# A change to a kernel

A Trainium2 kernel in raw Bass for eight cores. Each change is traced through the code before it is run; then its result is given, and at the end why.

## The inputs

From the reference program:

~~~python
D_MODEL = 2048
BATCH = 8
SEQ = 2048
DEPTH = 1
D_MIX = D_MODEL
A_HEADS = 8
A_HEAD_DIM = D_MIX // 2 // A_HEADS
A_WIDTH = A_HEADS * A_HEAD_DIM
CHUNK = 128
B_WIDTH = D_MIX - A_WIDTH
CONV_W = 3
IN_COLS = 2 * A_WIDTH + 3 * B_WIDTH
N_GROUPS = 4
EXPERTS_PER_GROUP = 8
N_EXPERTS = N_GROUPS * EXPERTS_PER_GROUP
TOP_K = 2
D_EXPERT = D_MODEL // 4
MOE_BLOCK = 128
N_MOD = 6
EPS = 1e-6
def setup_inputs(seed: int = 0) -> dict:
    key = jax.random.key(seed)
    ks = jax.random.split(key, 24)
    f32 = jnp.float32
    nrm = lambda k, shape, sc: jax.random.normal(k, shape, f32) * sc
    L = DEPTH
    return {
        "x": jax.random.normal(ks[0], (BATCH, SEQ, D_MODEL), f32),
        "c": jax.random.normal(ks[1], (BATCH, D_MODEL), f32),
        "w_ada": nrm(ks[2], (L, D_MODEL, N_MOD * D_MODEL), 0.5 * D_MODEL ** -0.5),
        "b_ada": nrm(ks[3], (L, N_MOD * D_MODEL), 0.02),
        "norm1_g": 1.0 + nrm(ks[4], (L, D_MODEL), 0.02),
        "w_in": nrm(ks[5], (L, D_MODEL, IN_COLS), D_MODEL ** -0.5),
        "w_out": nrm(ks[6], (L, D_MIX, D_MODEL), D_MIX ** -0.5),
        "gmlp_w_s": nrm(ks[7], (L, A_HEADS, CHUNK, CHUNK), CHUNK ** -0.5),
        "gmlp_b_s": 1.0 + nrm(ks[8], (L, A_HEADS, CHUNK), 0.02),
        "gmlp_v_gain": 1.0 + nrm(ks[9], (L, A_HEADS, A_HEAD_DIM), 0.02),
        "conv_w": nrm(ks[10], (L, CONV_W, B_WIDTH), CONV_W ** -0.5),
        "conv_b": nrm(ks[11], (L, B_WIDTH), 0.02),
        "norm2_g": 1.0 + nrm(ks[12], (L, D_MODEL), 0.02),
        "w_router_group": nrm(ks[13], (L, D_MODEL, N_GROUPS), D_MODEL ** -0.5),
        "b_router_group": nrm(ks[14], (L, N_GROUPS), 0.01),
        "w_router_expert": nrm(ks[15], (L, D_MODEL, N_EXPERTS), D_MODEL ** -0.5),
        "b_router_expert": nrm(ks[16], (L, N_EXPERTS), 0.01),
        "w_gate_up": nrm(ks[17], (L, N_EXPERTS, D_MODEL, 2 * D_EXPERT), D_MODEL ** -0.5),
        "w_down": nrm(ks[18], (L, N_EXPERTS, D_EXPERT, D_MODEL), D_EXPERT ** -0.5),
        "w_ada_final": nrm(ks[19], (D_MODEL, 2 * D_MODEL), 0.5 * D_MODEL ** -0.5),
        "b_ada_final": nrm(ks[20], (2 * D_MODEL,), 0.02),
        "norm_f_g": 1.0 + nrm(ks[21], (D_MODEL,), 0.02),
    }
~~~

## The kernel

This version passes the check below. Parts that the changes do not touch are left out, as marked.

~~~python
import contextlib
import numpy as np
import concourse.bass as bass
import concourse.mybir as mybir
from concourse.bass_utils import run_bass_kernel_spmd
F32 = mybir.dt.float32
BF16 = mybir.dt.bfloat16
I32 = mybir.dt.int32
AF = mybir.ActivationFunctionType
ALU = mybir.AluOpType
AX = mybir.AxisListType
EPS = 1e-6
BIG = 30000.0
D, S, AW, BW = 2048, 2048, 1024, 1024
NG, EPG, DE, TN = 4, 8, 512, 512
H = AW // 128
NE = NG * EPG
NR = NG + NE
KD = D // 128
NT = S // 128
TPQ = TN // 128
NQ = S // TN
BWC = BW // 128
KE = DE // 128
UT = 256
NU = NE + (2 * S - NE) // UT
NPC = 6
PIECE = KD * 256
NRING = 4
LEAD = 2
NHG = 4
# ... lines 32 to 37 stand in the diff
class Count:
    def __init__(self):
        self.n = 0
    def now(self):
        return self.n
# ... lines 43 to 45 left out
class Plan:
    def __init__(self):
        self.number, self.bank, self.emptied, self.before = {}, {}, {}, {}
# ... lines 49 to 51 left out
    def group(self, key, by):
        g = len(self.number)
        self.number[key] = g + 1
        self.bank[key] = g % 6
        self.before[key] = self.of_bank[g % 6]
        self.n[by] += 1
        self.emptied[key] = (by, self.n[by])
        self.of_bank[g % 6] = key
    def rows(self, place):
# ... lines 61 to 68 stand in the diff
                self.rows(("v", qd, t))
            for h in (2 * qd, 2 * qd + 1):
                for tq in range(NQ):
                    self.group(("u", h, tq), "act")
# ... lines 73 to 93 left out
def row_halves(place):
    part, i, t = place
    if part == "v":
        return {5: (5 * i,), 10: (5 * i + 1,), 15: (5 * i + 2,)}.get(t, ())
    if part == "u":
        return (5 * (i // 2) + 3 + i % 2,) if t == 1 else ()
    return (20 + 7 * (i // 2) + 4 * (i % 2) + t,) if t < 3 or i % 2 == 0 else ()
def build():
    nc = bass.Bass("TRN2", target_bir_lowering=False)
    def din(name, shape, dt=F32):
# ... lines 104 to 110 stand in the diff
    n2g_d = din("norm2_g", [8, 256])
    w_in_d = din("w_in", [40, 128, KD * 128])
    w_out_d = din("w_out", [4, 128, KD * 512])
    wsT_d = din("wsT", [128, H * 128])
    bs_d = din("b_s", [H * 128])
    vg_d = din("v_gain", [128, H])
    cw_d = din("conv_w_pk", [128, 3 * BWC])
    cbias_d = din("conv_b_pk", [128, BWC])
    wr_d = din("wr", [128, KD * NR])
    rb_d = din("rb", [NR])
    wgu_d = din("w_gate_up", [NE, 128, 4, PIECE])
    wdn_d = din("w_down", [NE, 128, 2, PIECE])
    w_adaf_d = din("w_ada_final", [16, 128, KD * 256])
    b_adaf_d = din("b_ada_final", [16, 256])
    nfg_d = din("norm_f_g", [8, 256])
    ident_d = din("ident", [128, 128])
    triu_d = din("triu", [128, 128])
    triu0_d = din("triu0", [128, 128])
    ecst_d = din("ecst", [128, NE])
    rec_d = din("rec", [128, NT * 2 * 4], I32)
    unit_d = din("unit", [128, 2, NU])
    wrow_d = din("wrow", [128, NU * NPC])
    pid_d = din("pid", [128, 2])
# ... lines 134 to 139 left out
    plan = Plan()
    es = contextlib.ExitStack()
    with es:
        def sb(name, shape, dt=F32, stack=es):
            return stack.enter_context(nc.sbuf_tensor(name, list(shape), dt))
        def sem(name):
            return es.enter_context(nc.semaphore(name))
        pe, act, dve, pool, sp = nc.tensor, nc.scalar, nc.vector, nc.gpsimd, nc.sync
        identb = sb("identb", [128, 128], BF16)
        recs = sb("recs", [128, NT, 2, 4], I32)
# ... lines 150 to 153 left out
        rstd = sb("rstd", [128, 3, NT])
        big = sb("big", [128, 32768], BF16)
        thru = sb("thru", [128, 24576], BF16)
        bigf, thruf = big[:].bitcast(F32), thru[:].bitcast(F32)
        stage = [bigf[:, i * PIECE:(i + 1) * PIECE] for i in range(4)] + [thruf[:, i * PIECE:(i + 1) * PIECE] for i in range(2)]
        psT = es.enter_context(nc.psum_tensor("psT", [128, KD * 128], BF16))
        ps = [es.enter_context(nc.psum_tensor(f"ps{i}", [128, 512], F32)) for i in range(6)]
# ... lines 161 to 170 stand in the diff
        row_in, gain_in, row_ready, row_out = (sem(n) for n in ("row_in", "gain_in", "row_ready", "row_out"))
        wout_full, vec_in = [sem(f"wout_full{j}") for j in range(4)], [sem(f"vec_in{j}") for j in range(3)]
        x1_done, h2_ready = sem("x1_done"), sem("h2_ready")
        x1_out, h2_out = [sem(f"x1_out{j}") for j in range(3)], [sem(f"h2_out{j}") for j in range(2)]
        g_shift, g_exp, e_diff, e_exp = sem("g_shift"), sem("g_exp"), sem("e_diff"), sem("e_exp")
        chosen, place_ready, scattered = sem("chosen"), sem("place_ready"), sem("scattered")
        w_pre, w_in_place = sem("w_pre"), [sem(f"w_in_place{j}") for j in range(NPC)]
        gate2_in, hg_clear = sem("gate2_in"), sem("hg_clear")
        tk_full, hg_full = [sem(f"tk_full{j}") for j in range(4)], [sem(f"hg_full{j}") for j in range(NHG)]
        cast_a, cast_d = sem("cast_a"), sem("cast_d")
        htr_done, hgT_a, hgT_b, gu_done = sem("htr_done"), sem("hgT_a"), sem("hgT_b"), sem("gu_done")
        silu_done, act_done, dn_done, y_done = sem("silu_done"), sem("act_done"), sem("dn_done"), sem("y_done")
        y_out = [sem(f"y_out{j}") for j in range(NY)]
        mod_in, yy_full, x1_full = sem("mod_in"), [sem(f"yy_full{j}") for j in range(NEND)], [sem(f"x1_full{j}") for j in range(NEND)]
        pair_done, summed, f_squared, f_meaned, f_rooted, f_ready = (
            sem(n) for n in ("pair_done", "summed", "f_squared", "f_meaned", "f_rooted", "f_ready"))
        out_done = [sem(f"out_done{j}") for j in range(NEND)]
        chained = Count()
        def step(ins):
            return ins._wait_ge(chain, chained.now()).then_inc(chain, chained.up())
# ... lines 191 to 195 left out
        with contextlib.ExitStack() as s2:
            triub = sb("triub", [128, 128], BF16, s2)
            onesb = sb("onesb", [128, 128], BF16, s2)
            ecst = sb("ecst_t", [128, NE], F32, s2)
            unit = sb("unit_t", [128, 2, NU], F32, s2)
            wrow = sb("wrow_t", [128, NU, NPC], F32, s2)
            pid = sb("pid_t", [128, 2], F32, s2)
            cw = sb("cw", [128, 3, BWC], F32, s2)
            cbias = sb("cbias", [128, BWC], F32, s2)
            vgain = sb("vgain", [128, H], F32, s2)
            wrb = sb("wrb", [128, KD, NR], BF16, s2)
            rbb = sb("rbb", [128, NR], F32, s2)
            cact = sb("cact", [128, KD], F32, s2)
            cactb = sb("cactb", [128, KD], BF16, s2)
            bcol = sb("bcol", [128, 2 * KD], F32, s2)
            ncol = sb("ncol", [128, KD], F32, s2)
            mod1 = sb("mod1", [128, 2 * KD], F32, s2)
# ... lines 213 to 223 left out
            h1T = turn[:].rearrange("p (k t) -> p k t", t=S)
            yT = big[:].rearrange("p (k t) -> p k t", t=S)
            late = bigf[:, 8192:]
            wmT = late[:, 0:1024].rearrange("p (h t) -> p h t", t=128)
            bsb = late[:, 1024:2048].rearrange("p (h t) -> p h t", t=128)
            vt = [late[:, 2048 + 256 * j:2304 + 256 * j] for j in range(2)]
            vsq = late[:, 2560:2816]
            vsum, vrt = late[:, 2816:2848], late[:, 2848:2880]
            mk0 = late[:, 2880:3008]
# ... lines 233 to 242 stand in the diff
            cv = [tmp[:, 2056 + 512 * j:2568 + 512 * j] for j in range(2)]
            otmp = tmp[:, 0:1024]
            h2b = [tmp[:, 1024 * (j + 1):1024 * (j + 2)].bitcast(BF16) for j in range(2)]
            wout = [thru[:, 8192 * og:8192 * (og + 1)].rearrange("p (k n) -> p k n", n=512) for og in range(3)]
# ... lines 247 to 253 left out
            mi = spare[:, 3400:3400 + NE].bitcast(I32)
            mu = spare[:, 3440:3440 + NE]
            cum = [spare[:, 3480 + 64 * j:3480 + 64 * j + 2 * NE] for j in range(2)]
            widf = spare[:, 3072:3072 + NPC * NU].rearrange("p (u c) -> p u c", c=NPC)
# ... lines 258 to 269 stand in the diff
            def piece_columns(i):
                if i < 16:
                    qd, j = divmod(i, 4)
                    return 8 + 2 * qd + j if j < 2 else 2 * qd + j - 2
                jj, j = divmod(i - 16, 3)
                return (24, 32, 16)[j] + jj
            def piece_group(i):
                if i < 16:
                    qd, j = divmod(i, 4)
                    return plan.number[("v", qd, NT - 1) if j < 2 else ("u", 2 * qd + j - 2, NQ - 1)]
                jj, j = divmod(i - 16, 3)
# ... lines 281 to 303 stand in the diff
                def pieces(upto):
                    while nxt.now() < min(upto, 40):
                        pool_piece(nxt.now())
                        nxt.up()
                for qd in range(4):
# ... lines 309 to 321 left out
                for og in range(4):
                    if og == 0:
                        pool.wait_ge(mm_done, plan.number["row", NROW - 1])
                    elif og == 1:
                        pool.wait_ge(mm_done, max(piece_group(36), plan.number["z", H - 1, NQ - 1]))
                    else:
                        pool.wait_ge(mm_done, in_done)
                    pool.dma_start(out=wout[og].rearrange("p k n -> p (k n)"), in_=w_out_d[og]).then_inc(wout_full[og], 16)
                pool.wait_ge(list_empty, 16)
                for ti in range(NT):
                    pool.wait_ge(place_ready, 2 * (ti // TPQ + 1))
                    for kk in range(2):
# ... lines 334 to 366 stand in the diff
                    sp.dma_start(out=vec, in_=modv_d[v].partition_broadcast(128)).then_inc(vec_in[j], 16)
                    sp.dma_start(out=xq[j], in_=x_d[j * 128:(j + 1) * 128, :]).then_inc(x_full[j], 16)
                for t in range(NT):
                    rows = slice(t * 128, (t + 1) * 128)
                    sp.wait_ge(x1_done, t + 1)
                    sp.dma_start(out=x1_d[rows, :], in_=xq[t % 3]).then_inc(x1_out[t % 3], 16)
                    sp.wait_ge(h2_ready, t + 1)
                    sp.dma_start(out=h2_d[rows, :], in_=h2b[t % 2]).then_inc(h2_out[t % 2], 16)
                    if t + 3 < NT:
                        sp.wait_ge(x1_out[t % 3], 16 * (t // 3 + 1))
                        sp.dma_start(out=xq[t % 3], in_=x_d[(t + 3) * 128:(t + 4) * 128, :]).then_inc(x_full[t % 3], 16)
                sp.wait_ge(mm_done, plan.number["o", NT - 1, 3])
                for i in range(NPC):
                    sp.dma_start(out=stage[i], in_=wgu_d[0, :, i, :] if i < 4 else wdn_d[0, :, i - 4, :]).then_inc(w_pre, 16)
                for j in range(3):
# ... lines 382 to 389 stand in the diff
                act.activation(out=rstd[:, st, t:t + 1], in_=rstd[:, st, t:t + 1], func=AF.Sqrt).then_inc(rooted, 1)
            def act_turned(st, t):
# ... lines 392 to 422 stand in the diff
                            act.activation(out=yT[:, h, tq * TN:(tq + 1) * TN], in_=ps[plan.bank["u", h, tq]][:], func=AF.Gelu_apprx_tanh).then_inc(emptied["act"], 1)
                            if h % 2 == 0 and tq == 1:
                                act.wait_ge(v_meaned, qd + 1)
                                act.activation(out=vrt, in_=vrt, func=AF.Sqrt).then_inc(v_rooted, 1)
                for jj in range(BWC):
                    for tq in range(NQ):
                        n = NQ * jj + tq
                        act.wait_ge(mm_done, plan.number["c", jj, tq])
                        if jj == 0 and tq == 0:
                            act.wait_ge(list_empty, 16)
                        if n >= 2:
                            act.wait_ge(emptied["dve"], plan.emptied["x", (n - 2) // NQ, (n - 2) % NQ][1])
                        act.activation(out=cT[n % 2], in_=ps[plan.bank["c", jj, tq]][:], func=AF.Copy).then_inc(emptied["act"], 1)
# ... lines 436 to 450 left out
            def dve_norm(st, t):
                dve.wait_ge(squared, NT * st + t + 1)
                dve.tensor_scalar(out=rstd[:, st, t:t + 1], in0=ssum[:, st, t:t + 1], scalar1=1.0 / D, scalar2=EPS, op0=ALU.mult,
                                  op1=ALU.add).then_inc(meaned, 1)
                dve.wait_ge(rooted, NT * st + t + 1)
                dve.reciprocal(out=rstd[:, st, t:t + 1], in_=rstd[:, st, t:t + 1]).then_inc(chain, chained.up())
            def dve_turned(st, t):
                dve.wait_ge(tr_done, NT * st + t + 1)
                out = h1T[:, hk:, t * 128:(t + 1) * 128] if st == 0 else h2T[:, hk:, :]
                dve.tensor_copy(out=out, in_=psT[:, hk * 128:].rearrange("p (k t) -> p k t", t=128)).then_inc(turned_d, 1)
            gains = Count()
            def dve_row(n):
                key = ("row", n)
                dve.wait_ge(mm_done, plan.number[key])
                dve.wait_ge(row_in, 16 * (n + 1))
                if n > 0:
                    dve.wait_ge(row_out, 16 * n)
                dve.tensor_tensor(out=rowv[0:1, :], in0=ps[plan.bank[key]][0:1, :256], in1=rbias[0:1, :], op=ALU.add).then_inc(emptied["dve"], 1)
                dve.wait_ge(emptied["dve"], plan.emptied[key][1])
                if row_gain(n) is not None:
                    gains.up()
                    dve.wait_ge(gain_in, 16 * gains.now())
                    step(dve.scalar_tensor_tensor(out=rowv[0:1, :], in0=rowv[0:1, :], scalar=1.0, in1=rgain[0:1, :], op0=ALU.add, op1=ALU.mult))
                    dve.wait_ge(chain, chained.now())
                dve.engine_nop().then_inc(row_ready, 1)
            def dve_v(qd, t):
                key = ("v", qd, t)
                dve.wait_ge(emptied["act"], plan.emptied[key][1])
                step(dve.tensor_tensor(out=vsq, in0=vt[t % 2], in1=vt[t % 2], op=ALU.mult))
                if t == 0 and qd > 0:
                    dve.wait_ge(mm_done, plan.number["z", 2 * qd - 1, NQ - 1])
                dve.tensor_copy(out=vn[:, t, :], in_=vt[t % 2]).then_inc(v_used, 1)
                step(dve.tensor_reduce(out=vsum[:, 2 * t:2 * t + 2], in_=vsq.rearrange("p (h d) -> p h d", d=128), axis=AX.X, op=ALU.add))
# ... lines 484 to 490 left out
            def dve_z(h, tq):
                key = ("z", h, tq)
                cs = slice(tq * TN, (tq + 1) * TN)
# ... lines 494 to 500 left out
            def dve_conv(jj, tq):
                n = NQ * jj + tq
                j = n % 2
                cs = slice(tq * TN, (tq + 1) * TN)
# ... lines 505 to 521 left out
            def dve_out(t, og):
                key = ("o", t, og)
                cs = slice(og * 512, (og + 1) * 512)
# ... lines 525 to 532 left out
            def dve_h2(t):
# ... lines 534 to 540 left out
                for c in range(2):
                    cs = slice(c * 1024, (c + 1) * 1024)
# ... lines 543 to 592 left out
            def dve_units():
# ... lines 594 to 624 left out
                step(dve.tensor_tensor(out=rowf, in0=base[:, 1:].unsqueeze(2).to_broadcast([128, NU, 2]),
                                       in1=pid[:].unsqueeze(1).to_broadcast([128, NU, 2]), op=ALU.add))
                step(dve.tensor_copy(out=rowidx[:], in_=rowf))
                step(dve.tensor_tensor(out=far[:, 1:], in0=cur[:, 1:], in1=cur[:, :NU], op=ALU.is_equal))
                for c0, c1, n in ((0, 4, 4), (4, 6, 2)):
                    step(dve.tensor_scalar(out=base[:, 1:], in0=cur[:, 1:], scalar1=float(128 * n), scalar2=None, op0=ALU.mult))
# ... lines 631 to 671 stand in the diff
                        dve_row(n)
                    dve.wait_ge(v_rooted, qd + 1)
                    step(dve.reciprocal(out=vrt, in_=vrt))
                    dve_fold(2 * qd)
                    dve_fold(2 * qd + 1)
# ... lines 677 to 683 left out
                for jj in range(BWC):
                    for tq in range(NQ):
                        dve_conv(jj, tq)
                        for n in row_halves(("b", jj, tq)):
                            dve_row(n)
                for t in range(NT + 2):
# ... lines 690 to 696 stand in the diff
                        key = ("logit", t - 2)
                        dve.wait_ge(mm_done, plan.number[key])
                        dve.tensor_tensor(out=lg[:, (t - 2) % TPQ, :], in0=ps[plan.bank[key]][:, :NR], in1=rbb[:], op=ALU.add
                                          )._wait_ge(chain, chained.now()).then_inc(emptied["dve"], 1)
# ... lines 701 to 707 left out
                    if 1 <= t <= NT:
                        if t >= 2:
                            dve.wait_ge(mm_done, plan.number["logit", t - 2])
# ... lines 711 to 715 left out
            def bank(key):
                if plan.before[key] is not None:
                    by, count = plan.emptied[plan.before[key]]
                    pe.wait_ge(emptied[by], count)
                return ps[plan.bank[key]]
            def pe_group(key, n, pairs):
                b = bank(key)
                for k, (lhsT, rhs) in enumerate(pairs):
                    m = pe.matmul(b[:, :n], lhsT=lhsT, rhs=rhs, start=(k == 0), stop=(k == len(pairs) - 1))
                m.then_inc(mm_done, 1)
            def pe_piece(i):
# ... lines 727 to 733 stand in the diff
                m.then_inc(mm_done, 1)
            def pe_turn(st, t):
                pe.wait_ge(normed if st == 0 else h2_ready, t + 1)
                n = NT * st + t
                if n >= 1:
                    pe.wait_ge(turned_a, n)
                    pe.wait_ge(turned_d, n)
                src = xn[t % 2] if st == 0 else h2b[t % 2]
                for k in range(KD):
                    m = pe.transpose(out=psT[:, k * 128:(k + 1) * 128], in_=src[:, k * 128:(k + 1) * 128], identity=identb[:])
                m.then_inc(tr_done, 1)
# ... lines 745 to 747 left out
            def pe_rank(j):
                pe.wait_ge(chosen, j + 1)
                b = bank(("rank", j))
                for tt in range(TPQ):
                    ti = TPQ * j + tt
# ... lines 753 to 782 stand in the diff
                            pe_group(("u", h, tq), 512, [(ring[:, s, k, :], h1T[:, k, tq * TN:(tq + 1) * TN]) for k in range(KD)])
                            for n in row_halves(("u", h, tq)):
                                pe_row(n)
                        pe.wait_ge(v_folded, h + 1)
                        for tq in range(NQ):
# ... lines 788 to 791 left out
                            m.then_inc(mm_done, 1)
# ... lines 793 to 799 left out
                pe.wait_ge(y_ready, NQ * H)
                pe.wait_ge(emptied["dve"], plan.emptied["b", BWC - 1, NQ - 1][1])
# ... lines 802 to 825 left out
        with contextlib.ExitStack() as s4:
            ring = [sb(f"ring{j}", [128, PIECE], BF16, s4) for j in range(NRING - 1)] + [thru[:, 5 * PIECE:6 * PIECE]]
# ... lines 828 to 945 left out
            def dve_moe():
# ... lines 947 to 954 left out
                for g in range(NG_):
# ... lines 956 to 968 left out
                    if i >= 4:
                        for b in range(2):
                            n = 2 * u + b
                            for o in range(2):
                                d = 8 * u + 4 * (i - 4) + 2 * b + o
                                cs = slice((2 * (i - 4) + o) * 512, (2 * (i - 4) + o + 1) * 512)
# ... lines 975 to 979 left out
            def pe_turn(n):
                pe.wait_ge(hg_full[n % NHG], 16 * (n // NHG + 1))
                if n >= 1:
                    pe.wait_ge(hgT_a, n)
                    pe.wait_ge(hgT_b, n)
                for k in range(KD):
                    m = pe.transpose(out=psT[:, k * 128:(k + 1) * 128], in_=hg[n % NHG][:, k * 128:(k + 1) * 128], identity=identb[:])
                m.then_inc(htr_done, 1)
# ... lines 988 to 1031 left out
        with contextlib.ExitStack() as s5:
# ... lines 1033 to 1061 left out
            def dve_sum(ti):
                j = ti % NEND
                dve.wait_ge(x1_full[j], 16 * (ti // NEND + 1))
                for o in range(4):
                    n = 4 * ti + o
                    cs = slice(o * 512, (o + 1) * 512)
# ... lines 1068 to 1102 left out
def _tile_w(w, cw):
    K_, N_ = w.shape
    return np.ascontiguousarray(w.reshape(K_ // 128, 128, N_ // cw, cw).transpose(2, 1, 0, 3), dtype=np.float32)
def host_shared(w_ada, b_ada, norm1_g, w_in, w_out, gmlp_w_s, gmlp_b_s, gmlp_v_gain, conv_w, conv_b, norm2_g,
                w_router_group, b_router_group, w_router_expert, b_router_expert, w_gate_up, w_down, w_ada_final,
                b_ada_final, norm_f_g, **_):
    def f(a):
        return np.ascontiguousarray(a, dtype=np.float32)
# ... lines 1111 to 1117 stand in the diff
        "b_s": f(gmlp_b_s[0].reshape(-1)), "v_gain": f(gmlp_v_gain[0].T),
        "conv_w_pk": f(conv_w[0].reshape(3, BWC, 128).transpose(2, 0, 1).reshape(128, -1)),
        "conv_b_pk": f(conv_b[0].reshape(BWC, 128).T),
        "norm2_g": f(norm2_g[0].reshape(8, 256)),
        "wr": f(np.concatenate([w_router_group[0], w_router_expert[0]], axis=1).reshape(KD, 128, NR).transpose(1, 0, 2).reshape(128, -1)),
# ... lines 1123 to 1130 left out
        "ecst": np.tile((np.arange(NE) * S).astype(np.float32)[None, :], (128, 1)),
        "rec": np.ascontiguousarray(np.stack([np.stack([tok, 2 * tok + kk, 0 * tok, 0 * tok], axis=-1) for kk in range(2)], axis=2
                                             ).reshape(128, -1).astype(np.int32)),
        "unit": np.ascontiguousarray(np.tile(np.stack([np.arange(NU) + 1, np.arange(NU) * NU])[None], (128, 1, 1)).astype(np.float32)),
        "wrow": np.ascontiguousarray(np.tile(np.concatenate([4 * p + np.arange(4)[None, :], 2 * p + np.arange(2)[None, :]], axis=1)[:, None, :],
# ... lines 1136 to 1154 left out
~~~

## The check

Each version is built for the chip and then run in the instruction-level simulator with its race detector on. The run must end, and the outputs must be finite and agree with the reference within bounds. A version can fail by a data race, a semaphore race, a deadlock, NaN or inf, wrong values, a read of memory that it has not written, or a refusal by the build. The simulator fills memory that was never written with NaN and refuses most reads of bytes that still belong to an earlier tile. The race detector takes semaphore waits and drains, with what follows from them, as order. Queue order serves between TensorE's matmuls and transposes, except in the row-tile case below; on another engine it does not order a compute instruction's write after an earlier compute instruction's read, whatever the distance. It also counts as data races, when nothing orders them, two engines on one PSUM bank and 32-partition quadrant, reads included; two matmuls from different row tiles of one tiling mode into one bank and quadrant; and two Pool instructions in which different Q7 cores both read or both write the same 16 partitions, the cores being counted from each operand's start partition. A wait on an engine's compute instruction covers its earlier compute instructions. Most reads of SBUF or PSUM bytes last written under another tensor's name are refused, padding included.

## Change 1, to the kernel above

~~~diff
--- before.py
+++ after.py
@@ -32,6 +32,7 @@
 NY = 4
 FAR = 1.0e6
 NCOL = 16
+NCP = 32
 NCONST = 14
 NEND = 4
 NONE = 2 * S
@@ -61,8 +62,6 @@
         for n in row_halves(place):
             self.group(("row", n), "dve")
     def order(self):
-        for i in range(NCOL):
-            self.group(("col", i), "dve")
         for qd in range(4):
             for t in range(NT):
                 self.group(("v", qd, t), "act")
@@ -104,7 +103,8 @@
         return nc.dram_tensor(name, list(shape), dt, kind="ExternalInput").ap()
     x_d = din("x", [S, D])
     c_d = din("c_pk", [128, KD])
-    w_ada_d = din("w_ada", [48, 128, KD * 256])
+    w_col_d = din("w_col", [NCP, 128, KD * 128])
+    w_ada_d = din("w_ada", [32, 128, KD * 256])
     bcol_d = din("b_col", [128, 2 * KD])
     ncol_d = din("n_col", [128, KD])
     b_ada_d = din("b_ada", [48, 256])
@@ -161,10 +161,11 @@
         phase_end = sem("phase_end")
         c_in, sp_const, pool_const, setup, list_empty = (sem(n) for n in ("c_in", "sp_const", "pool_const", "setup", "list_empty"))
         c_act, cols_ready, mm_done, tr_done = (sem(n) for n in ("c_act", "cols_ready", "mm_done", "tr_done"))
+        col_full, col_cast_a, col_cast_d, col_used = [sem(f"col_full{j}") for j in range(4)], sem("col_cast_a"), sem("col_cast_d"), sem("col_used")
         emptied = {"act": sem("act_emptied"), "dve": sem("dve_emptied")}
-        half_full, w_full = [sem(f"half_full{j}") for j in range(6)], [sem(f"w_full{j}") for j in range(6)]
+        half_full, w_full = [sem(f"half_full{j}") for j in range(2)], [sem(f"w_full{j}") for j in range(6)]
         chain = sem("dve_chain")
-        x_full = [sem(f"x_full{j}") for j in range(3)]
+        x_full, xa_full = [sem(f"x_full{j}") for j in range(3)], [sem(f"xa_full{j}") for j in range(4)]
         squared, meaned, rooted, normed = (sem(n) for n in ("squared", "meaned", "rooted", "normed"))
         turned_a, turned_d, modded_a, modded_d = (sem(n) for n in ("turned_a", "turned_d", "modded_a", "modded_d"))
         v_used, v_meaned, v_rooted, v_folded, y_ready = (sem(n) for n in ("v_used", "v_meaned", "v_rooted", "v_folded", "y_ready"))
@@ -233,10 +234,12 @@
             ztmp = [late[:, 3072 + 512 * j:3584 + 512 * j] for j in range(2)]
             wv = [late[:, 4096 + 1024 * j:5120 + 1024 * j].bitcast(BF16).rearrange("p (t q) -> p t q", q=128) for j in range(2)]
             xn = [late[:, 6144 + 1024 * j:7168 + 1024 * j].bitcast(BF16) for j in range(2)]
-            xa = [bigf[:, D * j:D * (j + 1)] for j in range(3)]
-            half = [thru[:, 4096 * j:4096 * (j + 1)].rearrange("p (k n) -> p k n", n=256) for j in range(6)]
+            xa = [bigf[:, D * j:D * (j + 1)] for j in range(4)]
+            half = [thru[:, 4096 * j:4096 * (j + 1)].rearrange("p (k n) -> p k n", n=256) for j in range(2)]
             vn = thru[:, 8192:12288].rearrange("p (t d) -> p t d", d=256)
             ring = thru[:, 12288:24576].rearrange("p (j k n) -> p j k n", j=6, n=128)
+            raw = [thruf[:, 2048 * j:2048 * (j + 1)] for j in range(3)] + [late[:, 4096:6144]]
+            colb = [ring[:, j, :, :] for j in (0, 1, 4, 5)]
             none, identf = tmp[:, 0:2048].bitcast(I32), tmp[:, 2048:2176]
             cT = [tmp[:, 512 * j:512 * (j + 1)] for j in range(2)]
             pre = [tmp[:, 1024 + 516 * j:1538 + 516 * j] for j in range(2)]
@@ -258,12 +261,12 @@
             recf = recs[:].rearrange("p t k f -> p (t k f)").bitcast(F32).rearrange("p (t k f) -> p t k f", k=2, f=4)
             gv1p, sh1p = mod1[:, KD:], mod1[:, :KD]
             hk = KD // 2
-            KA = 11
+            KA = 13
             VEC = ("gate1", "sh2", "gv2", "gate2", "shf", "gvf")
             in_done = plan.number["b", BWC - 1, NQ - 1]
             NROW = 48
             def row_source(n):
-                return (w_ada_d[NCOL + n], b_ada_d[NCOL + n:NCOL + n + 1, :]) if n < 32 else (w_adaf_d[n - 32], b_adaf_d[n - 32:n - 31, :])
+                return (w_ada_d[n], b_ada_d[NCOL + n:NCOL + n + 1, :]) if n < 32 else (w_adaf_d[n - 32], b_adaf_d[n - 32:n - 31, :])
             def row_gain(n):
                 v = VEC[n // 8]
                 return {"gv2": n2g_d, "gvf": nfg_d}[v][n % 8:n % 8 + 1, :] if v in ("gv2", "gvf") else None
@@ -281,23 +284,23 @@
                 return plan.number["cxb"[j], jj, NQ - 1]
             def pool_piece(i):
                 slot = (i + 2) % 6
-                if i < 6:
-                    pool.wait_ge(mm_done, plan.number["col", {0: 15, 1: 10, 2: 11}[slot // 2]])
-                else:
+                if 2 <= i < 6:
+                    pool.wait_ge(col_used, NCP - 4 + (4, 5, 0, 1).index(slot) % 2 + (3 if i < 4 else 1))
+                elif i >= 6:
                     pool.wait_ge(mm_done, piece_group(i - 6))
                 pool.dma_start(out=ring[:, slot, :, :].rearrange("p k n -> p (k n)"), in_=w_in_d[piece_columns(i)]).then_inc(w_full[slot], 16)
             def pool_half(n):
-                pool.wait_ge(mm_done, plan.number[("col", 12 + n) if n < 2 else ("row", n - 2)])
+                if n < 2:
+                    pool.wait_ge((col_cast_d, col_cast_a)[n], NCP // 2)
+                else:
+                    pool.wait_ge(mm_done, plan.number["row", n - 2])
                 pool.dma_start(out=half[n % 2].rearrange("p k n -> p (k n)"), in_=row_source(n)[0]).then_inc(half_full[n % 2], 16)
             def pool_mix():
-                for i in range(NCOL):
-                    if i >= 6:
-                        pool.wait_ge(mm_done, plan.number["col", i - 6])
-                    pool.dma_start(out=half[i % 6].rearrange("p k n -> p (k n)"), in_=w_ada_d[i]).then_inc(half_full[i % 6], 16)
-                    if i == 5:
-                        pool.dma_start(out=triub[:], in_=triu_d).then_inc(pool_const, 16)
-                        pool.dma_start(out=wrb[:].rearrange("p k n -> p (k n)"), in_=wr_d).then_inc(pool_const, 16)
-                for i in range(6):
+                for i in range(2):
+                    pool_piece(i)
+                pool.dma_start(out=triub[:], in_=triu_d).then_inc(pool_const, 16)
+                pool.dma_start(out=wrb[:].rearrange("p k n -> p (k n)"), in_=wr_d).then_inc(pool_const, 16)
+                for i in (4, 5, 2, 3):
                     pool_piece(i)
                 nxt = Count()
                 nxt.n = 6
@@ -334,33 +337,51 @@
                         pool.indirect_dma_start(out=list_d, out_offset=bass.IndirectOffsetOnAxis(ap=place[:, ti, kk:kk + 1], axis=0),
                                                 in_=recs[:, ti, kk, :], in_offset=None).then_inc(scattered, 16)
                 pool.wait_ge(scattered, 32 * 16)
-            def sp_row(n):
+            def sp_row_begin(n):
                 if n > 0:
                     sp.wait_ge(row_ready, n)
                 sp.dma_start(out=rbias[0:1, :], in_=row_source(n)[1]).then_inc(row_in, 16)
                 if row_gain(n) is not None:
                     sp.dma_start(out=rgain[0:1, :], in_=row_gain(n)).then_inc(gain_in, 16)
+            def sp_row_end(n):
                 sp.wait_ge(row_ready, n + 1)
                 sp.dma_start(out=modv_d[n // 8:n // 8 + 1, n % 8 * 256:(n % 8 + 1) * 256], in_=rowv[0:1, :]).then_inc(row_out, 16)
+            def sp_x(t):
+                sp.wait_ge(normed, t - 3)
+                sp.dma_start(out=xa[t % 4], in_=x_d[t * 128:(t + 1) * 128, :]).then_inc(xa_full[t % 4], 16)
+            def sp_consts():
+                for out, in_ in ((ecst[:], ecst_d), (pid[:], pid_d), (recs[:].rearrange("p t k f -> p (t k f)"), rec_d), (unit[:], unit_d),
+                                 (wrow[:].rearrange("p u c -> p (u c)"), wrow_d), (wmT.rearrange("p h t -> p (h t)"), wsT_d), (mk0, triu0_d),
+                                 (bsb.rearrange("p h t -> p (h t)"), bs_d.partition_broadcast(128)), (vgain[:], vg_d),
+                                 (cw[:].rearrange("p a b -> p (a b)"), cw_d), (cbias[:], cbias_d), (rbb[:], rb_d.partition_broadcast(128))):
+                    sp.dma_start(out=out, in_=in_).then_inc(sp_const, 16)
             def sp_mix():
                 for out, in_ in ((cact[:], c_d), (identf, ident_d)):
                     sp.dma_start(out=out, in_=in_).then_inc(c_in, 16)
                 for out, in_ in ((bcol[:], bcol_d), (ncol[:], ncol_d)):
                     sp.dma_start(out=out, in_=in_).then_inc(sp_const, 16)
-                for t in range(3):
-                    sp.dma_start(out=xa[t], in_=x_d[t * 128:(t + 1) * 128, :]).then_inc(x_full[t], 16)
-                for out, in_ in ((ecst[:], ecst_d), (pid[:], pid_d), (recs[:].rearrange("p t k f -> p (t k f)"), rec_d), (unit[:], unit_d),
-                                 (wrow[:].rearrange("p u c -> p (u c)"), wrow_d), (wmT.rearrange("p h t -> p (h t)"), wsT_d), (mk0, triu0_d),
-                                 (bsb.rearrange("p h t -> p (h t)"), bs_d.partition_broadcast(128)), (vgain[:], vg_d),
-                                 (cw[:].rearrange("p a b -> p (a b)"), cw_d), (cbias[:], cbias_d), (rbb[:], rb_d.partition_broadcast(128))):
-                    sp.dma_start(out=out, in_=in_).then_inc(sp_const, 16)
-                for t in range(3, NT):
-                    sp.wait_ge(normed, t - 2)
-                    sp.dma_start(out=xa[t % 3], in_=x_d[t * 128:(t + 1) * 128, :]).then_inc(x_full[t % 3], 16)
+                for t in range(4):
+                    sp.dma_start(out=xa[t], in_=x_d[t * 128:(t + 1) * 128, :]).then_inc(xa_full[t], 16)
+                for i in range(NCP):
+                    if i >= 4:
+                        sp.wait_ge((col_cast_d, col_cast_a)[i % 2], (i - 4) // 2 + 1)
+                    sp.dma_start(out=raw[i % 4], in_=w_col_d[i]).then_inc(col_full[i % 4], 16)
+                    if i == 8:
+                        sp_consts()
+                    if i in (24, 28):
+                        sp_x(4 + (i - 24) // 4)
+                sp_row_begin(0)
+                for t in range(6, NT):
+                    sp_x(t)
+                    if t == 12:
+                        sp_row_end(0)
+                        sp_row_begin(1)
                 sp.wait_ge(setup, 1)
                 sp.dma_start(out=list_d.rearrange("(p n) f -> p (n f)", p=128), in_=none).then_inc(list_empty, 16)
-                for n in range(NROW):
-                    sp_row(n)
+                for n in range(1, NROW):
+                    if n > 1:
+                        sp_row_begin(n)
+                    sp_row_end(n)
                 sp.wait_ge(row_out, 16 * NROW)
                 sp.wait_ge(mm_done, in_done)
                 for j, (vec, v) in enumerate(((gate1b, 0), (sh2b, 1), (gv2b, 2))):
@@ -382,8 +403,6 @@
                     sp.wait_ge(x1_out[j], 16 * len(range(j, NT, 3)))
                 for j in range(2):
                     sp.wait_ge(h2_out[j], 16 * NT // 2)
-            def x_count(t, again):
-                return 16 * (t // 3 + 1 + (len(range(t % 3, NT, 3)) if again else 0))
             def act_norm(st, t, src, junk):
                 act.activation(out=junk, in_=src, func=AF.Square, accum_out=ssum[:, st, t:t + 1]).then_inc(squared, 1)
                 act.wait_ge(meaned, NT * st + t + 1)
@@ -392,31 +411,52 @@
                 act.wait_ge(tr_done, NT * st + t + 1)
                 out = h1T[:, :hk, t * 128:(t + 1) * 128] if st == 0 else h2T[:, :hk, :]
                 act.activation(out=out, in_=psT[:, :hk * 128].rearrange("p (k t) -> p k t", t=128), func=AF.Copy).then_inc(turned_a, 1)
+            def act_x(t):
+                act.wait_ge(xa_full[t % 4], 16 * (t // 4 + 1))
+                if t >= 2:
+                    act.wait_ge(tr_done, t - 1)
+                act_norm(0, t, xa[t % 4], xn[t % 2])
+                if t % 4 or t >= 8:
+                    act_turned(0, t - 1)
+            def act_modulate(tq):
+                cs = slice(tq * TN, (tq + 1) * TN)
+                act.wait_ge(turned_d, TPQ * (tq + 1))
+                for k in range(KA, KD):
+                    act.activation(out=h1T[:, k, cs], in_=h1T[:, k, cs], func=AF.Identity, scale=gv1p[:, k:k + 1], bias=sh1p[:, k:k + 1]).then_inc(modded_a, 1)
+            def act_v(qd, t):
+                n = NT * qd + t
+                act.wait_ge(mm_done, plan.number["v", qd, t])
+                if n >= 2:
+                    act.wait_ge(v_used, n - 1)
+                act.activation(out=vt[t % 2], in_=ps[plan.bank["v", qd, t]][:, :256], func=AF.Gelu_apprx_tanh).then_inc(emptied["act"], 1)
             def act_mix():
                 act.wait_ge(c_in, 32)
                 act.activation(out=cactb[:], in_=cact[:], func=AF.Silu).then_inc(c_act, 1)
                 act.wait_ge(setup, 3)
-                for t in range(NT):
-                    act.wait_ge(x_full[t % 3], x_count(t, False))
-                    if t >= 2:
-                        act.wait_ge(tr_done, t - 1)
-                    act_norm(0, t, xa[t % 3], xn[t % 2])
-                    if t >= 1:
-                        act_turned(0, t - 1)
-                act_turned(0, NT - 1)
+                for t in range(4):
+                    act_x(t)
+                act_turned(0, 3)
+                for i in range(1, NCP, 2):
+                    act.wait_ge(col_full[i % 4], 16 * (i // 4 + 1))
+                    if i >= 4:
+                        act.wait_ge(col_used, i - 3)
+                    act.activation(out=colb[i % 4].rearrange("p k n -> p (k n)"), in_=raw[i % 4], func=AF.Copy).then_inc(col_cast_a, 1)
                 act.wait_ge(cols_ready, 1)
-                for tq in range(NQ):
-                    cs = slice(tq * TN, (tq + 1) * TN)
-                    act.wait_ge(turned_d, TPQ * (tq + 1))
-                    for k in range(KA, KD):
-                        act.activation(out=h1T[:, k, cs], in_=h1T[:, k, cs], func=AF.Identity, scale=gv1p[:, k:k + 1], bias=sh1p[:, k:k + 1]).then_inc(modded_a, 1)
+                act_modulate(0)
+                for t in range(4, NT + 2):
+                    if t < NT:
+                        act_x(t)
+                    elif t == NT:
+                        act_turned(0, NT - 1)
+                    if t >= 8 and t % 4 == 0:
+                        act_modulate(t // 4 - 1)
+                    if t % 4 == 1:
+                        for tt in range(t - 5, t - 1):
+                            act_v(0, tt)
                 for qd in range(4):
                     for t in range(NT):
-                        n = NT * qd + t
-                        act.wait_ge(mm_done, plan.number["v", qd, t])
-                        if n >= 2:
-                            act.wait_ge(v_used, n - 1)
-                        act.activation(out=vt[t % 2], in_=ps[plan.bank["v", qd, t]][:, :256], func=AF.Gelu_apprx_tanh).then_inc(emptied["act"], 1)
+                        if qd > 0:
+                            act_v(qd, t)
                     for h in (2 * qd, 2 * qd + 1):
                         for tq in range(NQ):
                             act.wait_ge(mm_done, plan.number["u", h, tq])
@@ -631,41 +671,61 @@
                     step(dve.scalar_tensor_tensor(out=base[:, 1:], in0=far[:, 1:], scalar=FAR, in1=base[:, 1:], op0=ALU.mult, op1=ALU.add))
                     step(dve.tensor_tensor(out=widf[:, :, c0:c1], in0=base[:, 1:].unsqueeze(2).to_broadcast([128, NU, n]), in1=wrow[:, :, c0:c1], op=ALU.add))
                 step(dve.tensor_copy(out=widx[:], in_=widf))
+            def dve_x(t):
+                dve_norm(0, t)
+                if t >= 2:
+                    dve.wait_ge(tr_done, t - 1)
+                dve.tensor_scalar(out=xn[t % 2], in0=xa[t % 4], scalar1=rstd[:, 0, t:t + 1], scalar2=None, op0=ALU.mult
+                                  )._wait_ge(chain, chained.now()).then_inc(normed, 1)
+                if t % 4 or t >= 8:
+                    dve_turned(0, t - 1)
+            def dve_modulate(tq):
+                cs = slice(tq * TN, (tq + 1) * TN)
+                dve.wait_ge(turned_a, TPQ * (tq + 1))
+                dve.wait_ge(turned_d, TPQ * (tq + 1))
+                for k in range(KA):
+                    dve.tensor_scalar(out=h1T[:, k, cs], in0=h1T[:, k, cs], scalar1=gv1p[:, k:k + 1], scalar2=sh1p[:, k:k + 1],
+                                      op0=ALU.mult, op1=ALU.add).then_inc(modded_d, 1)
             def dve_mix():
                 dve.memset(none, NONE).then_inc(setup, 1)
                 dve.memset(onesb[:], 1.0).then_inc(setup, 1)
                 dve.memset(ssum[:], 0.0).then_inc(setup, 1)
                 dve.wait_ge(c_in, 32)
                 dve.tensor_copy(out=identb[:], in_=identf).then_inc(setup, 1)
-                for t in range(NT):
-                    dve_norm(0, t)
-                    if t >= 2:
-                        dve.wait_ge(tr_done, t - 1)
-                    dve.tensor_scalar(out=xn[t % 2], in0=xa[t % 3], scalar1=rstd[:, 0, t:t + 1], scalar2=None, op0=ALU.mult
-                                      )._wait_ge(chain, chained.now()).then_inc(normed, 1)
-                    if t == 0:
-                        dve.wait_ge(sp_const, 16 * NCONST)
-                        step(dve.tensor_tensor(out=wmT, in0=wmT, in1=mk0.unsqueeze(1).to_broadcast([128, H, 128]), op=ALU.mult))
-                    dve.wait_ge(mm_done, plan.number["col", t])
-                    dve.tensor_tensor(out=mod1[:, 2 * t:2 * t + 2], in0=ps[plan.bank["col", t]][:, 0:2], in1=bcol[:, 2 * t:2 * t + 2], op=ALU.add).then_inc(emptied["dve"], 1)
-                    if t >= 1:
-                        dve_turned(0, t - 1)
-                dve_turned(0, NT - 1)
+                for t in range(4):
+                    dve_x(t)
+                dve_turned(0, 3)
+                for i in range(0, NCP, 2):
+                    dve.wait_ge(col_full[i % 4], 16 * (i // 4 + 1))
+                    if i >= 4:
+                        dve.wait_ge(col_used, i - 3)
+                    dve.tensor_copy(out=colb[i % 4].rearrange("p k n -> p (k n)"), in_=raw[i % 4]).then_inc(col_cast_d, 1)
+                dve.wait_ge(col_used, NCP)
+                dve.wait_ge(sp_const, 16 * NCONST)
+                step(dve.tensor_tensor(out=mod1[:], in0=ps[5][:, 0:NCP], in1=bcol[:], op=ALU.add))
                 dve.scalar_tensor_tensor(out=gv1p, in0=gv1p, scalar=1.0, in1=ncol[:], op0=ALU.add, op1=ALU.mult
-                                         )._wait_ge(emptied["dve"], NCOL).then_inc(cols_ready, 1)
+                                         )._wait_ge(chain, chained.now()).then_inc(cols_ready, 1)
                 dve.wait_ge(cols_ready, 1)
-                for tq in range(NQ):
-                    cs = slice(tq * TN, (tq + 1) * TN)
-                    dve.wait_ge(turned_a, TPQ * (tq + 1))
-                    dve.wait_ge(turned_d, TPQ * (tq + 1))
-                    for k in range(KA):
-                        dve.tensor_scalar(out=h1T[:, k, cs], in0=h1T[:, k, cs], scalar1=gv1p[:, k:k + 1], scalar2=sh1p[:, k:k + 1],
-                                          op0=ALU.mult, op1=ALU.add).then_inc(modded_d, 1)
+                dve_modulate(0)
+                for t in range(4, NT + 2):
+                    if t < NT:
+                        dve_x(t)
+                    elif t == NT:
+                        dve_turned(0, NT - 1)
+                    if t >= 8 and t % 4 == 0:
+                        dve_modulate(t // 4 - 1)
+                    if t % 4 == 1:
+                        for tt in range(t - 5, t - 1):
+                            dve_v(0, tt)
+                            for n in row_halves(("v", 0, tt)):
+                                dve_row(n)
+                step(dve.tensor_tensor(out=wmT, in0=wmT, in1=mk0.unsqueeze(1).to_broadcast([128, H, 128]), op=ALU.mult))
                 for qd in range(4):
-                    for t in range(NT):
-                        dve_v(qd, t)
-                        for n in row_halves(("v", qd, t)):
-                            dve_row(n)
+                    if qd > 0:
+                        for t in range(NT):
+                            dve_v(qd, t)
+                            for n in row_halves(("v", qd, t)):
+                                dve_row(n)
                     dve.tensor_scalar(out=vrt, in0=vsum, scalar1=1.0 / 128, scalar2=EPS, op0=ALU.mult, op1=ALU.add
                                       )._wait_ge(chain, chained.now()).then_inc(v_meaned, 1)
                     for n in row_halves(("u", 2 * qd, 1)):
@@ -690,7 +750,7 @@
                     if t < NT:
                         if t == 0:
                             dve.wait_ge(vec_in[0], 16)
-                        dve.wait_ge(x_full[t % 3], x_count(t, True))
+                        dve.wait_ge(x_full[t % 3], 16 * (t // 3 + 1))
                         for og in range(2):
                             dve_out(t, og)
                     if t >= 2:
@@ -727,7 +787,7 @@
                 pe.wait_ge(w_full[(i + 2) % 6], 16 * (i // 6 + 1))
                 return (i + 2) % 6
             def pe_row(n):
-                pe.wait_ge(half_full[n % 2], 16 * (3 + n // 2 + 1))
+                pe.wait_ge(half_full[n % 2], 16 * (n // 2 + 1))
                 b = bank(("row", n))
                 for k in range(KD):
                     m = pe.matmul(b[0:1, :256], lhsT=cactb[:, k:k + 1], rhs=half[n % 2][:, k, :], start=(k == 0), stop=(k == KD - 1))
@@ -753,30 +813,39 @@
                     for pt in range(ti + 1):
                         m = pe.matmul(b[:, tt * NE:(tt + 1) * NE], lhsT=onesb[:] if pt < ti else triub[:], rhs=A_all[:, pt, :], start=(pt == 0), stop=(pt == ti))
                 m.then_inc(mm_done, 1)
+            def pe_v(qd, t, s):
+                b = bank(("v", qd, t))[:, :256].rearrange("p (j n) -> p j n", n=128)
+                for k in range(KD):
+                    m = pe.matmul(b, lhsT=h1T[:, k, t * 128:(t + 1) * 128], rhs=ring[:, s:s + 2, k, :], start=(k == 0), stop=(k == KD - 1))
+                m.then_inc(mm_done, 1)
+                for n in row_halves(("v", qd, t)):
+                    pe_row(n)
             def pe_mix():
                 pe.wait_ge(c_act, 1)
                 pe.wait_ge(setup, 4)
-                for i in range(NCOL):
-                    pe.wait_ge(half_full[i % 6], 16 * (i // 6 + 1))
-                    b = bank(("col", i))
-                    for j in range(2):
-                        for k in range(KD):
-                            m = pe.matmul(b[:, j:j + 1], lhsT=half[i % 6][:, k, j * 128:(j + 1) * 128], rhs=cactb[:, k:k + 1], start=(k == 0), stop=(k == KD - 1))
-                    m.then_inc(mm_done, 1)
-                    pe_turn(0, i)
+                for t in range(4):
+                    pe_turn(0, t)
+                for i in range(NCP):
+                    pe.wait_ge((col_cast_d, col_cast_a)[i % 2], i // 2 + 1)
+                    for k in range(KD):
+                        m = pe.matmul(ps[5][:, i:i + 1], lhsT=colb[i % 4][:, k, :], rhs=cactb[:, k:k + 1], start=(k == 0), stop=(k == KD - 1))
+                    m.then_inc(col_used, 1)
+                s = pe_piece(0)
+                pe_piece(1)
+                for t in range(4, NT + 2):
+                    if t < NT:
+                        pe_turn(0, t)
+                    if t % 4 == 1:
+                        pe.wait_ge(modded_a, (KD - KA) * (t // 4))
+                        pe.wait_ge(modded_d, KA * (t // 4))
+                        for tt in range(t - 5, t - 1):
+                            pe_v(0, tt, s)
                 for qd in range(4):
-                    s = pe_piece(4 * qd)
-                    pe_piece(4 * qd + 1)
-                    for t in range(NT):
-                        if qd == 0 and t % TPQ == 0:
-                            pe.wait_ge(modded_a, (KD - KA) * (t // TPQ + 1))
-                            pe.wait_ge(modded_d, KA * (t // TPQ + 1))
-                        b = bank(("v", qd, t))[:, :256].rearrange("p (j n) -> p j n", n=128)
-                        for k in range(KD):
-                            m = pe.matmul(b, lhsT=h1T[:, k, t * 128:(t + 1) * 128], rhs=ring[:, s:s + 2, k, :], start=(k == 0), stop=(k == KD - 1))
-                        m.then_inc(mm_done, 1)
-                        for n in row_halves(("v", qd, t)):
-                            pe_row(n)
+                    if qd > 0:
+                        s = pe_piece(4 * qd)
+                        pe_piece(4 * qd + 1)
+                        for t in range(NT):
+                            pe_v(qd, t, s)
                     for h in (2 * qd, 2 * qd + 1):
                         s = pe_piece(4 * qd + 2 + h % 2)
                         for tq in range(NQ):
@@ -1111,7 +1180,7 @@
     p = np.arange(128)[:, None]
     tok = np.arange(NT)[None, :] * 128 + p
     return {
-        "w_ada": _tile_w(w_ada[0], 256).reshape(48, 128, -1), "b_ada": f(b_ada[0].reshape(48, 256)),
+        "w_col": _tile_w(w_ada[0, :, :2 * D], 128).reshape(NCP, 128, -1), "w_ada": _tile_w(w_ada[0, :, 2 * D:], 256).reshape(32, 128, -1), "b_ada": f(b_ada[0].reshape(48, 256)),
         "b_col": f(b_ada[0, :2 * D].reshape(2 * KD, 128).T), "n_col": f(norm1_g[0].reshape(KD, 128).T),
         "w_in": _tile_w(w_in[0], 128).reshape(40, 128, -1), "w_out": _tile_w(w_out[0], 512).reshape(4, 128, -1),
         "wsT": f(gmlp_w_s[0].transpose(2, 0, 1).reshape(128, -1)),
~~~

### Trace

1. Hunks in order.
- `NCP = 32` is added, and `order()` drops the 16 `col` groups.
- `w_col_d` [32,128,2048] is new and `w_ada_d` shrinks to 32 blocks.
- New semaphores: `col_full`x4, `col_cast_a/d`, `col_used`, `xa_full`x4. `half_full` goes from 6 to 2.
- Buffers: `xa` has 4 slots, `half` 2; `raw` and `colb` are new aliases. `KA` is 13 and `row_source` is reindexed.
- Pool: the `pool_piece` and `pool_half` waits and the piece order change.
- SP: `sp_row` is split; x loads, column loads and constants interleave.
- ACT and DVE: casts are added, and quarter 0 of v interleaves with normalisation and modulation. `wmT` masking moves later.
- PE: columns go to `ps[5]`, with the same interleaving.
- Host: `w_col` and `w_ada` are repacked.

2. Shapes. `_tile_w(w_ada[:, :4096], 128)` gives [32,128,16,128], hence 2048 fp32 per partition, the width of each `raw`. Block i, column m is feature 128i+m, and `b_col` is `reshape(32,128).T`, so `mod1[:, i]` matches. Rows start at feature 4096: `w_ada_d[n]` is 256-wide block 16+n, paired with `b_ada_d[NCOL + n]`. These agree.

3. Does an alias overlap live data? `xa` covers `bigf` 0..8191 and `late` starts at 8192. `raw[0..2]` cover `thru` bf16 0..12287, that is `half[0]`, `half[1]` and `vn`. `raw[3]` is `late` 4096..6143, exactly `wv`; `xn` starts at 6144, and the constants in `late` end by 3008. `colb` uses ring slots 0, 1, 4, 5, while pieces 0 and 1 go to slots 2 and 3. Only successive reuse needs orders.

4. Column loads. SP before i=4 waits `col_cast_d` ≥ 1 (cast 0), i=5 waits `col_cast_a` ≥ 1 (cast 1), i=6 waits `col_cast_d` ≥ 2 (cast 2), and i=31 waits `col_cast_a` ≥ 14, which is cast 27. Each frees slot i%4. A cast waits `col_full[i%4]` ≥ 16*(i//4+1), and only one DMA per semaphore is in flight. From i=4 a cast waits `col_used` ≥ i-3, so PE has finished block i-4. PE waits for cast i. The rotation is closed.

5. Handover of the aliases. Piece 2 has slot 4, `colb[2]`, last block 30: wait 28+0+3=31. Piece 3, slot 5, block 31: 32. Piece 4, slot 0, block 28: 29. Piece 5, slot 1, block 29: 30. All are exact. `half[0]` waits `col_cast_d` ≥ 16 and `half[1]` `col_cast_a` ≥ 16, covering the last reads of `raw[0]` and `raw[1]`. `vn` is written by DVE after `col_used` ≥ 32, which covers cast 30 through PE. The same wait covers ACT's cast 31 from `raw[3]` before DVE can write `wv`.

6. PSUM. 32 groups each start and stop in one column of `ps[5]`. The Trainium skill says a starting matmul clears the bank's written bits but not its data, and no group is resumed, so earlier columns survive. DVE reads after `col_used` ≥ 32. Can v(0,5), bank 5 with `before` None, overwrite it too early? PE waits `modded_d` ≥ 13 before any v; those increments follow the `mod1` read on DVE. That wait closes the question.

7. Group counts. With `col` gone, g0..g5 are v0..v5, row 0 is g6 in bank 0, and v6 is g7. PE emits v and rows in that order, so `mm_done` numbers hold. The `mod1` operation now increments `chain`, not `emptied["dve"]`, matching the removed plan entries. `gv1p` waits on `chain` before reading `mod1`. `cols_ready` then orders ACT. `pe_row` expects 16*(n//2+1), matching the removed column uses of `half`.

8. x pipeline. `sp_x(4)` waits `normed` ≥ 1, `sp_x(15)` ≥ 12: tile t-4 has been normalised, and DVE's `squared` wait covers ACT's read of the same slot. `xa_full[t%4]` at t=15 is 64. Turns: t=1..3 do tiles 0..2, then tile 3 explicitly; t=4 does none; t=5..7 do 4..6; t=8 does 7, and so on; t=16 does 15. Each runs once on both engines.

9. Modulation. `dve_modulate` waits `turned_a` and `turned_d`, needed since k 0..12 spans both copies. ACT's k 13..15 lie in DVE's half, and it waits `turned_d`. PE at t=5 needs 3 and 13, at t=17 needs 12 and 52. Later tiles write other columns of `h1T`, so tile 8's turn does not touch tiles 4 to 7.

10. Is there a cycle among ACT, DVE and PE? At t=5 PE's turn 5 needs turn 4 copied, which both engines do after normalising tile 5. PE then runs v0..v3, ACT empties them, and DVE consumes them through `v_used`. At t=6 ACT's `squared` comes after v3, and nothing in v0..v3 needs tile 6. At t=8 the copies of tile 7 precede both modulations. At t=17 v12..v15 need only modulation 3. No cycle appears.

11. Does SP block at t=12? It has issued x12 after `normed` ≥ 9, then waits `row_ready` ≥ 1. Row 0 follows v5, run in iteration 9, needing x up to 9, bias row 0 (`sp_row_begin(0)`, issued before t=6) and `half[0]`. Then row 0 goes out and bias 1 is loaded; row 1 after v10 runs in iteration 13. `dve_row(1)` needs `row_out` ≥ 16, now issued. Row 2 follows v15 and needs bias 2, issued after `sp_row_end(1)`. The Pool lines that call `pool_half` are left out; the printed waits create no new dependency on row 0.

12. Constants and the moved mask. `sp_const` counts 2+12=14=`NCONST`, issued at i==8, before DVE's wait. The `wmT` product runs as a `step` before the first `dve_fold`. `list_empty` still precedes any `cT` write through ACT's wait. `identf` is untouched.

13. `x_full` now starts at zero when phase two loads `xq`, and DVE waits 16*(t//3+1), which matches. The allocation of `rbias` is left out; rows last into the conv phase, when `yT` in `big` is live.

14. xn reuse: ACT and DVE wait `tr_done` ≥ t-1 before slot t%2. Dropped waits in `pool_mix` go with the column loads removed there. Net new semaphores are seven.

15. Forecast. No fault was found. The riskiest new access is the column result in `ps[5]`, which the plan's bank rotation does not know. `pe.wait_ge(modded_d, KA * (t // 4))` orders v(0,5) after its read. The change should pass, with the residual doubt in the left-out Pool and row-buffer lines.

Verdict before the run: it passes the check (chance of passing: 86 in 100).

### Result

The version passed the check.

## Why change 1 passed

A near version deadlocked:

~~~text
DeadlockException: Deadlock detected!
simulate(): machine quiescent with 5 timeline(s) still parked — deadlock:
  Core 0: SP waits for DVE, DVE waits for SP.
  Core 0: SP is stuck at I-143 (EventSemaphore, just before kernel.py:350): normed (Sem138) is 10 and must be >= 11. DVE I-1610 (TensorScalarPtr, kernel.py:671) would add 1, but comes 17 instructions after I-1593, where DVE is stuck; 5 more instructions would add to it.
  Core 0: DVE is stuck at I-1593 (EventSemaphore, just before kernel.py:501): row_in (Sem148) is 0 and must be >= 16. SP I-149 (DMACopy, kernel.py:343) would add 16, but comes 6 instructions after I-143, where SP is stuck; 47 more instructions would add to it.
[cut]
~~~

From that version to this one:

~~~diff
--- before.py
+++ after.py
@@ -338,5 +338,5 @@
                                                 in_=recs[:, ti, kk, :], in_offset=None).then_inc(scattered, 16)
                 pool.wait_ge(scattered, 32 * 16)
-            def sp_row(n):
+            def sp_row_begin(n):
                 if n > 0:
                     sp.wait_ge(row_ready, n)
@@ -344,4 +344,5 @@
                 if row_gain(n) is not None:
                     sp.dma_start(out=rgain[0:1, :], in_=row_gain(n)).then_inc(gain_in, 16)
+            def sp_row_end(n):
                 sp.wait_ge(row_ready, n + 1)
                 sp.dma_start(out=modv_d[n // 8:n // 8 + 1, n % 8 * 256:(n % 8 + 1) * 256], in_=rowv[0:1, :]).then_inc(row_out, 16)
@@ -370,10 +371,16 @@
                     if i in (24, 28):
                         sp_x(4 + (i - 24) // 4)
+                sp_row_begin(0)
                 for t in range(6, NT):
                     sp_x(t)
+                    if t == 12:
+                        sp_row_end(0)
+                        sp_row_begin(1)
                 sp.wait_ge(setup, 1)
                 sp.dma_start(out=list_d.rearrange("(p n) f -> p (n f)", p=128), in_=none).then_inc(list_empty, 16)
-                for n in range(NROW):
-                    sp_row(n)
+                for n in range(1, NROW):
+                    if n > 1:
+                        sp_row_begin(n)
+                    sp_row_end(n)
                 sp.wait_ge(row_out, 16 * NROW)
                 sp.wait_ge(mm_done, in_done)
~~~

The easiest place to break was the shared SP queue, which carries both the x tiles and the bias rows. Row 0 runs after v5, in DVE's iteration t=9, and `dve_row` waits `row_in` ≥ 16. This version calls `sp_row_begin(0)` before `for t in range(6, NT)`, so that count does not depend on later tiles.

The near version issued every row load after that loop. Its message shows SP at `normed` 10, needing 11, which is the wait of `sp_x(14)`. DVE, with tiles 0 to 9 normalised, stood at `row_in` 0. The increment to 11 came 17 instructions behind DVE's wait, and the bias load 6 behind SP's.

Row 1, after v10 in iteration 13, needs `row_in` ≥ 32 and `row_out` ≥ 16. At t=12 `sp_row_end(0)` and `sp_row_begin(1)` supply both. By the printed waits this second move is not what removes the deadlock: the last x load needs `normed` ≥ 12, which DVE gives in iteration 11, so with only row 0's bias load moved SP would still leave the loop without waiting for row 1. SP gets there with `normed` ≥ 9 and waits only for row 0, which needs x no later than tile 9. Row 2 follows v15 in iteration 17, after all x loads are issued. Only the fully moved version was run; moving row 0 alone was not run. The rule, that a wait must not sit ahead of the work it needs on the same queue, comes from the code and the message.

The trace in hindsight. The cause was reached in step 11, which walks rows 0, 1 and 2 against `sp_x`. Recounted: `row_halves` gives rows 0, 1, 2 at v5, v10, v15; `sp_x(12)` needs `normed` ≥ 9; `NCONST` 14 equals 2+12; the semaphores grow by 11−4=7. Step 15 ranked the `ps[5]` read as riskiest, while the near run broke in the row interleave of step 11. Steps 11 and 13 leaned on left-out lines, the `pool_half` calls and the `rbias` allocation; the pass settles both for the check only, not for the chip.

To carry over. When work that consumes a load is moved earlier on one engine, check that the load is issued on its queue before any wait that this engine can meet only after consuming it, for each such row and not just the first.
